# A change to a kernel

A Trainium2 kernel in raw Bass. Each change is traced through the code before it is run; then its result is given, and at the end why.

## The inputs

From the reference program:

~~~python
D_MODEL = 1024
BATCH = 1
SEQ = 256
DEPTH = 2
N_HEADS_A = 8
HEAD_DIM_A = 64
KV_LATENT = 256
IDX_HEADS = 8
IDX_DIM = 64
TOPK_MAX = 256
Q_BLOCK = 128
SSM_D_INNER = 1024
SSM_HEADS = 16
SSM_HEAD_DIM = SSM_D_INNER // SSM_HEADS
SSM_GROUPS = 2
SSM_STATE = 128
SSM_CONV = 4
SSM_CHUNK = 128
SC_WIDTH = D_MODEL
SC_CONV = 3
D_FF = -(-8 * D_MODEL // (3 * 256)) * 256
EPS = 1e-6
A_SIZES = (N_HEADS_A * HEAD_DIM_A, KV_LATENT, IDX_HEADS * IDX_DIM, IDX_DIM, IDX_HEADS)
B_SIZES = (SSM_D_INNER, SSM_D_INNER + 2 * SSM_GROUPS * SSM_STATE, SSM_HEADS)
D_IN_EVEN = sum(A_SIZES) + sum(B_SIZES)
D_OUT_EVEN = N_HEADS_A * HEAD_DIM_A + SSM_D_INNER
DEPTH_2 = 1
HEAD_DIM = 64
FOX_HEADS = 8
SWA_HEADS = 8
SWA_KV_HEADS = 2
SWA_GROUP = SWA_HEADS // SWA_KV_HEADS
WINDOW = 128
ROPE_THETA = 10000.0
N_GROUPS = 8
EXPERTS_PER_GROUP = 8
N_EXPERTS = N_GROUPS * EXPERTS_PER_GROUP
TOP_K = 2
D_EXPERT = D_MODEL // 2
MOE_BLOCK = 128
FOX_W = FOX_HEADS * HEAD_DIM
N_IN = sum(IN_SPLITS)
def setup_inputs(seed=0):
    out = dict(first_inputs(seed))
    for name, value in second_inputs(seed + 1).items():
        if name != "x":
            out[name + "_2"] = value
    return out
def setup_inputs(seed=0):
    import zlib
    import numpy as np
    out = dict(_drawn_inputs(seed))
    spreads = {}
    factors = {'l0_kv_norm': 5.283,
     'l1_ffn_norm': 3.944,
     'b_gate_2': 8.0,
     'attn_sinks_2': 5.156,
     'b_group_2': 8.0,
     'b_expert_2': 7.894,
     'l0_conv_b': 2.671,
     'l0_ssm_norm': 3.369}
    for name, (base, spread) in spreads.items():
        noise = np.random.default_rng([zlib.crc32(name.encode()), seed]).standard_normal(out[name].shape)
        drawn = base * np.exp(spread * noise) if base else spread * noise
        out[name] = __import__('jax').numpy.asarray(drawn.astype(out[name].dtype))
    for name, factor in factors.items():
        out[name] = (out[name] * factor).astype(out[name].dtype)
    return out
~~~

## The kernel

This version passes the check below. Parts that the changes do not touch are left out, as marked.

~~~python
from contextlib import ExitStack
import numpy as np
import concourse.bass as bass
from concourse import mybir
F32 = mybir.dt.float32
F32R = mybir.dt.float32r
I32 = mybir.dt.int32
ALU = mybir.AluOpType
ACT = mybir.ActivationFunctionType
AX_X = mybir.AxisListType.X
P = 128
T = 256
NT = T // P
D = 1024
KD = D // P
# ... lines 16 to 19 left out
DH = 64
# ... lines 21 to 26 left out
D_FF = 2816
N_MISC = LATENT + 8 + 16 + 2 * DH
NF = D_FF // P
# ... lines 30 to 37 left out
HI_SLOTS = 4
FFN_RING = 4
# ... lines 40 to 73 left out
        bank = self.cursor % 8
# ... lines 75 to 88 left out
        for name, before in pairs:
# ... lines 90 to 100 left out
    def bank(self, name):
        return self.place[name][0]
# ... lines 103 to 105 left out
        drainer, _, k = self.info[name]
        return self.sem[drainer], k
    def bank_free(self, name):
        before = self.place[name][1]
        if before is None or before not in self.info:
            return None
        return self.drained(before)
class WeightRing:
    def __init__(self, landed):
# ... lines 115 to 117 left out
        self.last = [None] * SLOTS
        self.unit = {}
    def add(self, name, n_dma, release, slot=None):
        if slot is None:
            slot, self.next = self.next % SLOTS, self.next + 1
        before = self.last[slot]
        self.dmas[slot] += n_dma
        self.unit[name] = (slot, before, 16 * self.dmas[slot])
        self.last[slot] = release
        return slot
    def slot(self, name):
        return self.unit[name][0]
    def landed(self, name):
        slot, _, value = self.unit[name]
        return self.landed_sem[slot], value
    def vacated(self, name):
        return self.unit[name][1]
class SplitOrder:
    def __init__(self, ring_plan, high, low):
        self.ring_plan, self.high_sem, self.low_sem = ring_plan, high, low
        self.unit = {}
    def add(self, name, words, release, at=None):
# ... lines 140 to 142 left out
        else:
            slot = None
            before = [u[3] for u in self.unit.values() if u[2] is None and u[1] < at + words and at < u[1] + u[4]]
        self.unit[name] = (len(self.unit) + 1, at, slot, release, words, [r for r in before if r])
    def high(self, name):
        return self.high_sem, self.unit[name][0]
    def low(self, name):
        return self.low_sem, self.unit[name][0]
    def vacated(self, name):
        last = {}
        for semaphore, value in self.unit[name][5]:
# ... lines 154 to 163 left out
def program(nc, d, out):
    with ExitStack() as ctx:
# ... lines 166 to 172 left out
        x = sb("x", [P, NT, D])
        norm_row = sb("norm_row", [P, D])
        stat = sb("stat", [P, STAT])
        w_router = sb("w_router", [P, KD, 72])
        with ExitStack() as float32_names:
            ring, xn, xnT, arena = [float32_names.enter_context(nc.sbuf_tensor(name, shape, F32)) for name, shape in (
                ("ring", [P, SLOTS, SLOT]), ("xn", [P, NT, D]), ("xnT", [P, KD, T]), ("arena", [P, ARENA]))]
        ring_r = [sb(f"ring_r{i}", [P, SLOT], F32R) for i in range(SLOTS)]
        stream_r, arena_r = sb("stream_r", [P, SLOT], F32R), sb("arena_r", [P, ARENA], F32R)
        xn_r, xnT_r = (stream_r[:, i * KD * T:(i + 1) * KD * T].rearrange("p (k t) -> p k t", k=KD) for i in range(2))
# ... lines 183 to 217 left out
        mix_hi = carve(12, T, of=arena_r)
# ... lines 219 to 225 left out
        z, convT = carve(NT, D), carve(NX, T)
# ... lines 227 to 245 left out
        sg_f, h_f, h_hi, h_lo = carve(2, T), carve(2, T), carve(2, T, of=arena_r), carve(2, T, of=arena_r)
# ... lines 247 to 251 left out
        HIGH = [ARENA - FFN_WORDS * (i + 1) for i in range(FFN_RING)]
# ... lines 253 to 260 left out
        first_squares, second_squares = (part(arena, squares_at + i * NT * D, (NT, D)) for i in range(2))
# ... lines 262 to 270 left out
        y_lo = carve(D, of=arena_r)
# ... lines 272 to 279 left out
        xg, y_hi = part(stream_r, KD * T, (KD, P)), part(stream_r, KD * T + KD * P, (D,))
# ... lines 281 to 291 left out
        psum = ctx.enter_context(nc.psum_tensor("psum", [P, 8, 512], F32))
        small_in, x_in, row_in, router_in = sem("small_in"), sem("x_in"), sem("row_in"), sem("router_in")
        router_gained = sem("router_gained")
        f_high, f_low, gain4_ready, ffn_scaled = sem("f_high"), sem("f_low"), sem("gain4_ready"), sem("ffn_scaled")
# ... lines 296 to 314 left out
        angles, sincos, roped = sem("angles"), sem("sincos"), sem("roped")
        sink_sub, sink_exp = sem("sink_sub"), sem("sink_exp")
        merged = sem("merged")
        ffn_in, ffn_silu, ffn_h, ffn_part = sem("ffn_in"), sem("ffn_silu"), sem("ffn_h"), sem("ffn_part")
        h_made, h_rounded, sc_split, y_high = sem("h_made"), sem("h_rounded"), sem("sc_split"), sem("y_high")
        z_silu, gates_ready = sem("z_silu"), sem("gates_ready")
        x_high, w_high, w_low = sem("x_high"), sem("w_high"), sem("w_low")
        x_final, scaled_ready = sem("x_final"), sem("scaled_ready")
        y_gated = sem("y_gated")
        r_sub, r_exp, r_gate, r_pass = sem("r_sub"), sem("r_exp"), sem("r_gate"), sem("r_pass")
        e_masked = sem("e_masked")
        x_rows, m_sel, m_xg, m_xg_hi, m_xg_lo = sem("x_rows"), sem("m_sel"), sem("m_xg"), sem("m_xg_hi"), sem("m_xg_lo")
        m_gate_mm, m_sel_turned, m_selT, m_gate = sem("m_gate_mm"), sem("m_sel_turned"), sem("m_selT"), sem("m_gate")
        m_hi, m_lo, m_unit, m_silu, m_h = sem("m_hi"), sem("m_lo"), sem("m_unit"), sem("m_silu"), sem("m_h")
        m_raw, m_fold, m_hT_hi, m_hT_lo = sem("m_raw"), sem("m_fold"), sem("m_hT_hi"), sem("m_hT_lo")
        m_y_hi, m_y_lo, m_sc, m_scd = sem("m_y_hi"), sem("m_y_lo"), sem("m_sc"), sem("m_scd")
        moe_done, out_ready, out_sent = sem("moe_done"), sem("out_ready"), sem("out_sent")
# ... lines 332 to 337 stand in the diff
        def plan_attention(kinds, others):
            items = [(kind, u) for kind in kinds for u in range(len(UNITS))]
            for t in range(len(items) + 3):
                if t < len(items):
                    kind, u = items[t]
                    if kind == "fox":
                        O.add(f"fox_b{u}", "dve")
                    O.add(f"{kind}_l{u}", "dve")
                for other in (others[t] if t < len(others) else ()):
                    O.add(*other)
                if 2 <= t < len(items) + 2:
                    kind, u = items[t - 2]
                    O.add(f"{kind}_t{u}", "act")
                if t >= 3:
                    kind, u = items[t - 3]
# ... lines 353 to 359 stand in the diff
            for b in range(2):
                O.hold(f"gu{n}_{b}")
            O.add(f"root{2 * n + 1}", "dve")
            plan_out(f"ffn{n}")
        plan_norm(0)
        for tc in range(NT):
            O.add(f"misc{tc}", "dve")
        O.add("ik", "act")
        for j in range(2):
            O.add(f"iq{j}", "act" if j == 0 else "dve")
        for u in range(len(UNITS)):
            O.add(f"il{u}", "act")
        for j in range(2):
            O.add(f"q{j}", "act")
        O.add("ckvT", "act")
        for j in range(NX // 2):
            O.add(f"xb{j}", "act")
# ... lines 377 to 390 left out
        O.claim_after(zip([f"out0_{tc}{h}" for tc, h in RES], ("mla_t4", "mla_o3", "mla_t5", "mla_o4")))
# ... lines 392 to 431 left out
        for tc, h in RES[:3]:
            O.add(f"out2_{tc}{h}", "dve")
        for tc, h in RES[:3]:
# ... lines 435 to 442 left out
        S = SplitOrder(W, w_high, w_low)
        for n, last, width, at in (("misc", "ik", N_MISC, HIGH_IN), ("iq", "iq1", 512, None), ("q", "q1", 512, None),
                                   ("xb0", "xb1", 512, HIGH_IN), ("kv", "v1", 0, None), ("xb1", "xb3", 512, None),
                                   ("xb2", "xb5", 512, HIGH_IN), ("z0", "z10", 512, None),
                                   ("z1", "z11", 512, None)):
# ... lines 448 to 454 left out
        def plan_rows(name, places):
            for i, at in enumerate(places):
# ... lines 457 to 461 left out
        def plan_ffn_weights(n):
            for j in range(NF):
                first = W.next
                slot = (first + j % FFN_RING) % SLOTS
                release = (ffn_part, n * (NF - 1) + j + 1) if j < NF - 1 else O.ready(f"ffn{n}_11")
                W.add(f"ffn{n}_{j}", 1, release, slot)
                S.add(f"ffn{n}_{j}", FFN_WORDS, release, FFN_HIGH[n][j % FFN_RING])
            FFN_SLOT[n] = [(W.next + b) % SLOTS for b in range(FFN_RING)]
            W.next += FFN_RING
# ... lines 471 to 476 left out
        for i, (n, last, width) in enumerate((("fq", "fq1", 512), ("fk", "fk1", 512), ("fv", "fv1", 512),
# ... lines 478 to 493 left out
        MOE_SLOT = [(W.next + u) % SLOTS for u in range(len(MOE))]
# ... lines 495 to 498 left out
        def bank(name):
            return psum[:, O.bank(name), :]
# ... lines 501 to 503 left out
        def high_half(name):
            _, at, slot, _, words, _ = S.unit[name]
# ... lines 506 to 514 left out
        def gain(n, k):
            return gain4[:, k:k + 1] if n == 4 else c(GAIN[n], k)
# ... lines 517 to 519 left out
        def hi_lo_passes(x_hi, x_lo, u_hi, u_lo):
            return ((x_hi, u_hi), (x_hi, u_lo), (x_lo, u_hi))
        PREFETCH = MOE[:SLOTS]
        @block.sync
        def _(sp):
# ... lines 525 to 536 left out
            def ffn(n, w):
                for j in range(FFN_RING):
                    load(f"ffn{n}_{j}", (ring[:, FFN_SLOT[n][j], 0:FFN_WORDS], w[j]))
                with sp.Fori(1, NF // FFN_RING) as i:
                    for b in range(FFN_RING):
                        sp.wait_ge(ffn_part, i * FFN_RING + (n * (NF - 1) + b - FFN_RING + 1))
                        sp.dma_start(ring[:, FFN_SLOT[n][b], 0:FFN_WORDS],
                                     w[bass.ds(i * FFN_RING + b, 1)].rearrange("a p n -> p (a n)")).then_inc(landed[FFN_SLOT[n][b]], 16)
                for j in range(NF // FFN_RING * FFN_RING, NF):
                    load(f"ffn{n}_{j}", (ring[:, FFN_SLOT[n][j % FFN_RING], 0:FFN_WORDS], w[j]))
# ... lines 547 to 560 left out
            ffn(0, d["ffn0"])
# ... lines 562 to 565 left out
            sp.dma_start(norm_row[:, :], d["final_norm"].to_broadcast([P, D])).then_inc(row_in, 16)
            ffn(1, d["ffn1"])
# ... lines 568 to 580 left out
            sp.dma_start(norm_row[:, :], d["moe_norm"].to_broadcast([P, D])).then_inc(row_in, 16)
# ... lines 582 to 584 left out
            for u, (kind, e) in enumerate(PREFETCH):
# ... lines 586 to 589 left out
            sp.dma_start(norm_row[:, :], d["final_norm2"].to_broadcast([P, D])).then_inc(row_in, 16)
# ... lines 591 to 597 left out
            def first_of_group(n, g8):
                for u, (kind, e) in enumerate(PREFETCH):
# ... lines 600 to 615 left out
        def _(pe):
# ... lines 617 to 621 left out
            def end(name, ins):
                seen[0] += 1
                assert O.ready(name)[1] == seen[0], name
                ins.then_inc(tile_ready, 1)
            def turn_rows(n, src, tc):
                for j in range(4):
                    for kk in range(2):
                        at = kk * T + tc * P
                        last = nc.tensor.transpose(bank(f"norm{n}_{j}")[:, at:at + P],
                                                   src[:, tc, (2 * j + kk) * P:(2 * j + kk + 1) * P], ident)
                    if tc == NT - 1:
                        end(f"norm{n}_{j}", last)
            def norm_T(n):
                for j in range(4):
                    begin(f"norm{n}_{j}")
                for tc in range(NT):
                    pe.wait_ge(xn_ready, tc + 1)
                    turn_rows(n, xn, tc)
# ... lines 640 to 646 stand in the diff
                        last = nc.tensor.transpose(bank(f"norm{n}_{k // 2}")[:, at:at + P], x[:, tc, k * P:(k + 1) * P], ident)
                        if tc == NT - 1 and k % 2 == 1:
                            end(f"norm{n}_{k // 2}", last)
            def normed(n):
                for j in (2, 3):
                    pe.wait_ge(*O.drained(f"norm{n}_{j}"))
            def halves(unit):
                pe.wait_ge(*S.low(unit))
                return high_half(unit), ring_r[W.slot(unit)]
            def project(dst, n_norm, u, columns_of, width=P):
                for k in range(KD):
                    for i, (a, w) in enumerate(hi_lo_passes(xnT_r, XN_LO[n_norm], *u)):
                        at = columns_of(k)
                        last = mm(dst, w[:, at:at + width], a[:, k, :], start=(k == 0 and i == 0),
                                  stop=(k == KD - 1 and i == 2))
                return last
            def project_pair(dst, n_norm, u, columns_of):
                for k in range(KD):
                    pe.wait_ge(f_low, n_norm * KD + k + 1)
                    for m in range(2):
                        for i, (a, w) in enumerate(hi_lo_passes(xnT_r, XN_LO[n_norm], *u)):
                            at = columns_of(k, m)
                            last = mm(dst[:, m * T:(m + 1) * T], w[:, at:at + P], a[:, k, :],
                                      start=(k == 0 and i == 0 and m == 0), stop=(k == KD - 1 and i == 2),
                                      skip_group_check=True)
# ... lines 672 to 683 left out
            def channels(name, unit, first, n_norm, count=2, n=512):
                u = halves(unit)
                begin(name)
                for m in range(count):
                    last = project(bank(name)[:, m * T:(m + 1) * T], n_norm, u, lambda k: k * n + (first + m) * P)
                end(name, last)
            def tokens(name, unit, tc, n_norm, width, n=512):
                u = halves(unit)
                begin(name)
                for k in range(KD):
                    for i, (a, w) in enumerate(hi_lo_passes(xnT_r, XN_LO[n_norm], *u)):
                        last = mm(bank(name)[:, 0:width], a[:, k, tc * P:(tc + 1) * P], w[:, k * n:k * n + width],
                                  start=(k == 0 and i == 0), stop=(k == KD - 1 and i == 2))
                end(name, last)
            def out_rows(name, src_hi, src_lo, n, ready=()):
                for tc, h in RES:
                    begin(f"{name}_{tc}{h}")
                for kc in range(4 * n):
# ... lines 702 to 715 stand in the diff
                tc, _, heads, wd = UNITS[u]
                name = f"fox_b{u}"
                begin(name)
                for i, h in enumerate(heads):
                    f0 = log_f[:, 0, h:h + 1].to_broadcast([P, P])
                    last = mm(bank(name)[:, i * wd:i * wd + P], f0, tri, start=True, stop=True)
                    if wd == T:
                        f1 = log_f[:, 1, h:h + 1].to_broadcast([P, P])
                        mm(bank(name)[:, i * wd + P:(i + 1) * wd], f0, ones, start=True, stop=False)
                        last = mm(bank(name)[:, i * wd + P:(i + 1) * wd], f1, tri, start=False, stop=True)
                end(name, last)
            OPERANDS = {
                "mla": (qT, lambda h: kT[:, h // 2, :], lambda h, s: v_tok[:, s, h * DH:(h + 1) * DH]),
                "fox": (qT, lambda h: kT[:, h // 2, :], lambda h, s: v_tok[:, s, h * DH:(h + 1) * DH]),
                "swa": (sqT, lambda h: skT[:, h // 4, :], lambda h, s: sv[:, s, (h // 4) * DH:(h // 4 + 1) * DH]),
            }
            def attention(kinds, others):
                def logits(kind, u):
# ... lines 734 to 737 left out
                    for i, h in enumerate(heads):
# ... lines 739 to 750 left out
                def mix(kind, u):
# ... lines 752 to 757 left out
                    for i, h in enumerate(heads):
# ... lines 759 to 770 left out
                    if t < len(others):
                        others[t]()
                    if 2 <= t < len(items) + 2:
                        turn(*items[t - 2])
                    if t >= 3:
                        mix(*items[t - 3])
            def ffn(n, before):
                residual_T(2 * n + 1, before)
                gu = [bank(f"gu{n}_{b}") for b in range(2)]
                for b in range(2):
                    begin(f"gu{n}_{b}")
                def unit(b, slot):
                    return arena_r[:, FFN_HIGH[n][b % FFN_RING]:][:, 0:FFN_WORDS], ring_r[slot]
                def gate_up(b, slot, m):
                    for k in range(KD):
                        for i, (a, w) in enumerate(hi_lo_passes(xnT_r, xn_lo_f, *unit(b, slot))):
                            last = mm(gu[b % 2][:, m * T:(m + 1) * T], w[:, (m * KD + k) * P:(m * KD + k + 1) * P],
# ... lines 788 to 804 stand in the diff
                pe.wait_ge(*S.low(f"ffn{n}_1"))
                spread_root(2 * n + 1)
                for m in range(2):
                    gate_up(1, s[1], m)
                for tc, h in RES:
                    begin(f"ffn{n}_{tc}{h}")
                pe.wait_ge(ffn_h, n * NF + 1)
                down(0, s[0], start=True)
                with pe.Fori(0, NF // FFN_RING) as i:
                    for b in range(1, FFN_RING + 1):
                        nxt = b + 1
                        slot = s[nxt % FFN_RING]
                        pe.wait_ge(w_low, i * FFN_RING + S.low(f"ffn{n}_{nxt}")[1])
                        for m in range(2):
                            gate_up(nxt, slot, m)
# ... lines 820 to 826 stand in the diff
                   start=True, stop=True)
            norm_T(0)
            for tc in range(NT):
                begin(f"misc{tc}")
            for k in range(KD):
                if k == 0:
                    pe.wait_ge(misc_low, 1)
                if k == KD // 2:
                    pe.wait_ge(*S.low("misc"))
                pe.wait_ge(f_low, k + 1)
                for tc in range(NT):
                    for i, (a, w) in enumerate(hi_lo_passes(xnT_r, xn_r, high_half("misc"), ring_r[W.slot("misc")])):
                        last = mm(bank(f"misc{tc}")[:, 0:280], a[:, k, tc * P:(tc + 1) * P], w[:, k * N_MISC:k * N_MISC + 280],
                                  start=(k == 0 and i == 0), stop=(k == KD - 1 and i == 2))
                    if k == KD - 1:
                        end(f"misc{tc}", last)
            begin("ik")
# ... lines 844 to 848 left out
            for u, (tc, _, heads, wd) in enumerate(UNITS):
                name = f"il{u}"
                begin(name)
                for i, h in enumerate(heads):
# ... lines 853 to 858 left out
            def keys_values():
# ... lines 860 to 863 left out
                for j in range(2):
                    begin(f"k{j}")
                    for m in range(2):
                        for kc in range(2):
                            last = mm(bank(f"k{j}")[:, m * T:(m + 1) * T], w_uk[:, kc, (2 * j + m) * P:(2 * j + m + 1) * P],
                                      ckvT[:, kc, :], start=(kc == 0), stop=(kc == 1))
                    end(f"k{j}", last)
                for s in range(NT):
                    begin(f"v{s}")
                    for kc in range(2):
                        last = mm(bank(f"v{s}"), ckvT[:, kc, s * P:(s + 1) * P], w_uv[:, kc, :],
                                  start=(kc == 0), stop=(kc == 1))
# ... lines 876 to 930 left out
                                 start=True, stop=True))
            def within(cc, g):
                name = f"y{cc}{g}"
                begin(name)
                for hq in (2 * g, 2 * g + 1):
                    pe.wait_ge(ssm_w, 4 * cc + hq + 1)
                    for i in range(4):
                        h = 4 * hq + i
                        last = mm(bank(name)[:, (h % 8) * DH:(h % 8 + 1) * DH], pT[:, hq % 2, i * P:(i + 1) * P],
                                  xdt[:, cc, h * DH:(h + 1) * DH], start=True, stop=True)
                    if hq % 2 == 0:
                        last.then_inc(ssm_y, 1)
                end(name, last)
            def across(g):
                pe.wait_ge(*O.drained(f"st{g}"))
                begin(f"yo{g}")
# ... lines 947 to 952 stand in the diff
                            at = kc % 4 * D + h * 512
# ... lines 954 to 962 stand in the diff
                out0_part(kc, mix_lo_1[:, kc, :], (tc,))
            def turn_group(g):
                pe.wait_ge(y_ready, 2 * g + 2)
                for j in (2 * g, 2 * g + 1):
                    name = f"yT{j}"
                    begin(name)
                    for kk in range(2):
                        for tc in range(NT):
                            at = kk * T + tc * P
                            last = nc.tensor.transpose(bank(name)[:, at:at + P],
                                                       y_tok[:, tc, (2 * j + kk) * P:(2 * j + kk + 1) * P], ident)
                    end(name, last)
            def channels_part(k):
                pe.wait_ge(y_low, k + 1)
                out0_part(4 + k, xnT_r[:, k, :])
            pe.wait_ge(*O.drained("mla_o3"))
# ... lines 979 to 1008 left out
            ffn(0, "out0")
# ... lines 1010 to 1022 left out
            out_rows("out1", lambda kc: sc_hi[:, kc, :], lambda kc: sc_lo[:, kc, :], 2,
                     [(sc_split, kc + 1) for kc in range(KD)])
            ffn(1, "out1")
# ... lines 1026 to 1075 left out
            def branch_half(n, j, m):
                name, first = f"{n}{j}", 0 if n == "pf" else 4
                u_hi, u_lo = halves(n)
# ... lines 1079 to 1081 left out
                for kc in range(4):
                    for i, (a, w) in enumerate(hi_lo_passes(mix_hi[:, first + kc, :], mix_lo_2[:, first + kc, :], u_hi, u_lo)):
                        last = mm(bank(name)[:, m * T:(m + 1) * T], w[:, kc * D + at:kc * D + at + P], a,
                                  start=(kc == 0 and i == 0), stop=(kc == 3 and i == 2))
# ... lines 1086 to 1105 left out
            def out2_part(tiles, chunks):
                for tc, h in tiles:
                    for kc in chunks:
                        u_hi, u_lo = halves(f"out2w{kc // 4}")
                        pe.wait_ge(merged, kc // 2 + 1)
                        at = kc % 4 * D + h * 512
                        for i, (a, b) in enumerate(hi_lo_passes(merged_hi[:, kc, :], merged_lo[:, kc, :], u_hi, u_lo)):
                            last = mm(bank(f"out2_{tc}{h}"), a[:, tc * P:(tc + 1) * P], b[:, at:at + 512],
                                      start=(kc == 0 and i == 0), stop=(kc == KD - 1 and i == 2))
# ... lines 1115 to 1132 left out
            for tc, h in RES:
                begin(f"out2_{tc}{h}")
            for kc in range(4):
                last = out2_part(RES, (kc,))
            last.then_inc(part_used, 1)
            out2_part(RES[:3], (4, 5, 6, 7))
            out2_part(RES[3:], (4, 5))
            for tc, h in RES[:3]:
                turn_added(tc, h)
            out2_part(RES[3:], (6, 7))
# ... lines 1143 to 1159 left out
            def expert_in(u, n):
# ... lines 1161 to 1165 left out
                u_hi, u_lo = w_hi[u % HI_SLOTS], ring_r[MOE_SLOT[u]]
                for k in range(KD):
                    for b in (u_hi, u_lo):
                        last = mm(dst, xg[:, k, :], b[:, k * D_EXPERT:(k + 1) * D_EXPERT], start=(k == 0 and b is u_hi),
                                  stop=(k == KD - 1 and b is u_lo))
# ... lines 1171 to 1183 left out
            def expert_out(u, n):
# ... lines 1185 to 1189 left out
                u_hi, u_lo = w_hi[u % HI_SLOTS], ring_r[MOE_SLOT[u]]
                for j in range(NE):
                    for b in (u_hi, u_lo):
                        for h in range(2):
                            last = mm(psum[:, Y_BANK[h], :], hT[:, e % 3, j, :], b[:, j * D + h * 512:j * D + (h + 1) * 512],
                                      start=(e == 0 and j == 0 and b is u_hi),
                                      stop=(e == PER_GROUP - 1 and j == NE - 1 and b is u_lo))
# ... lines 1197 to 1215 left out
            def send_back(n):
                pe.wait_ge(m_y_lo, n)
                for i, (tc, h) in enumerate(RES):
# ... lines 1219 to 1229 left out
            with pe.Fori(0, passes) as p:
                with pe.Fori(0, N_GROUPS) as g:
                    n = pe.snap(p * N_GROUPS + g)
                    pe.wait_ge(m_xg_lo, n + 1)
                    for u, (kind, e) in enumerate(MOE):
# ... lines 1235 to 1260 left out
        def _(act):
            A = nc.scalar.activation
            def square(n, source, dump=xn):
                for tc in range(NT):
                    act.wait_ge(*source(tc))
                    A(dump[:, tc, :], x[:, tc, :], ACT.Square, accum_out=ss[:, NORMS[n], tc:tc + 1]).then_inc(squares, 1)
            def added(name):
                return lambda tc: O.drained(f"{name}_{tc}1")
            def norm_T(n):
                for j in (0, 2):
                    act.wait_ge(*O.ready(f"norm{n}_{j}"))
                    for kk in range(2):
                        k = 2 * j + kk
                        last = A(xnT[:, k, :], bank(f"norm{n}_{j}")[:, kk * T:(kk + 1) * T], ACT.Copy, scale=c(GAIN[n], k))
                    last.then_inc(act_drained, 1)
            def norm_T_hi(n):
                for j in range(4):
# ... lines 1278 to 1285 stand in the diff
                    act.wait_ge(*release)
                hi = high_half(name)
                A(hi, ring[:, W.slot(name), 0:hi.shape[-1]], ACT.Copy).then_inc(w_high, 1)
            def copy(name, dst, width=512, func=ACT.Copy):
                act.wait_ge(*O.ready(name))
                src = bank(name)[:, 0:width]
                if len(dst.shape) == 3:
                    src = src.rearrange("p (a b) -> p a b", a=dst.shape[1])
                A(dst, src, func).then_inc(act_drained, 1)
            def nothing():
                pass
            def attention(kinds, others):
                def probs(kind, u):
                    K = KINDS[kind]
                    tc, at, heads, w = UNITS[u]
                    nh = len(heads)
                    act.wait_ge(logits_masked, K * NU + u + 1)
# ... lines 1303 to 1319 left out
            def first_hi(u):
                act.wait_ge(landed[MOE_SLOT[u]], MOE_BASE[u] + 16)
                A(w_hi[u], ring[:, MOE_SLOT[u], :], ACT.Copy).then_inc(m_hi, 1)
            def ffn(n, before, after):
                norm_T_hi(2 * n + 1)
                square(2 * n + 1, added(before))
                def silu(i, b):
                    act.wait_ge(ffn_scaled, i * FFN_RING + (n * NF + b + 1))
                    A(sg_f[:, b % 2, :], gate_n[:, b % 2, :], ACT.Silu).then_inc(ffn_silu, 1)
                with act.Fori(0, NF // FFN_RING) as i:
                    for b in range(FFN_RING):
                        nxt, slot = b + 2, FFN_SLOT[n][(b + 2) % FFN_RING]
                        act.wait_ge(landed[slot], i * 16 + W.landed(f"ffn{n}_{nxt}")[1])
                        A(arena_r[:, FFN_HIGH[n][nxt % FFN_RING]:][:, 0:FFN_WORDS], ring[:, slot, 0:FFN_WORDS],
                          ACT.Copy).then_inc(w_high, 1)
                        silu(i, b)
                silu(NF // FFN_RING, 0)
                split(after)
                silu(NF // FFN_RING, 1)
# ... lines 1339 to 1342 left out
            for i, done in enumerate((misc_high, w_high)):
                A(high_half("misc")[:, MISC_PART[i]], ring[:, W.slot("misc"), MISC_PART[i]], ACT.Copy).then_inc(done, 1)
# ... lines 1345 to 1362 left out
            for cc in range(2):
                last = A(ckvT[:, cc, :], bank("ckvT")[:, cc * T:(cc + 1) * T], ACT.Copy, scale=c("kv_norm", cc))
# ... lines 1365 to 1367 left out
            A(sp[:, 1, :], sp[:, 0, :], ACT.Exp, scale=-1.0).then_inc(sp_exp, 1)
# ... lines 1369 to 1376 left out
            for j in range(6):
# ... lines 1378 to 1380 left out
                A(xp[:, j % 2, :, 3:259], bank2(f"xb{j}"), ACT.Copy).then_inc(act_drained, 1)
# ... lines 1382 to 1416 left out
            def group_hi(g):
                for j in (2 * g, 2 * g + 1):
                    act.wait_ge(*O.ready(f"yT{j}"))
                    for kk in range(2):
                        k = 2 * j + kk
                        last = A(mix_hi[:, 4 + k, :], bank(f"yT{j}")[:, kk * T:(kk + 1) * T], ACT.Copy,
                                 scale=c("ssm_norm", k))
# ... lines 1424 to 1440 left out
            ffn(0, "out0", "l1_0")
# ... lines 1442 to 1451 left out
            ffn(1, "out1", "fq")
# ... lines 1453 to 1460 left out
            def scaled(name, tc, dst, a, b):
                return A(dst, bank(name)[:, a:b], ACT.Copy, scale=root12[:, tc:tc + 1])
# ... lines 1463 to 1473 left out
            A(f_u, f_tmp[:, 0, :], ACT.Exp, scale=-1.0).then_inc(f_exp, 1)
# ... lines 1475 to 1510 left out
            for tc, h in RES[:3]:
                name = f"norm5_{tc}{h}"
                act.wait_ge(*O.ready(name))
                A(xnT[:, 4 * h:4 * h + 4, tc * P:(tc + 1) * P], bank(name).rearrange("p (k t) -> p k t", k=4),
                  ACT.Copy).then_inc(act_drained, 1)
# ... lines 1516 to 1523 left out
            def split_hi(u, n):
# ... lines 1525 to 1527 left out
                A(w_hi[u % HI_SLOTS], ring[:, MOE_SLOT[at], :], ACT.Copy).then_inc(m_hi, 1)
            def gathered(n):
                act.wait_ge(m_xg, n + 1)
                A(xg[:, :, 0:CAP], psum[:, XG_BANK, :].rearrange("p (k c) -> p k c", k=KD), ACT.Copy).then_inc(m_xg_hi, 1)
            def selection(n):
                act.wait_ge(m_sel_turned, n + 1)
                A(sel_gT, psum[:, SMALL_BANK, 0:T], ACT.Copy).then_inc(m_selT, 1)
            with act.Fori(0, passes) as p:
                with act.Fori(0, N_GROUPS) as g:
                    n = act.snap(p * N_GROUPS + g)
                    for u, (kind, e) in enumerate(MOE):
                        if kind != "w2":
                            act.wait_ge(m_unit, n * NM + (u + 1))
                            A(h_raw[:, e % 2, 0 if kind == "w1" else 1, :], psum[:, H1_BANK if kind == "w1" else H3_BANK, :],
                              ACT.Copy).then_inc(m_raw, 1)
# ... lines 1543 to 1545 left out
                        if u in TURN_AT:
                            act.wait_ge(m_h, n * PER_GROUP + (TURN_AT[u] + 1))
                            A(hT[:, TURN_AT[u] % 3, :, 0:CAP], mid_e[:, :, :], ACT.Copy).then_inc(m_hT_hi, 1)
# ... lines 1549 to 1559 left out
                    for i in range(2):
                        A(y_hi[:, i * 512:(i + 1) * 512], psum[:, Y_BANK[i], :], ACT.Copy).then_inc(m_y_hi, 1)
# ... lines 1562 to 1568 left out
        def _(dve):
# ... lines 1570 to 1573 left out
                dve.wait_ge(*O.drained(name))
            def norm(n):
                for j in (1, 3):
                    dve.wait_ge(*O.ready(f"norm{n}_{j}"))
                    for kk in range(2):
                        k = 2 * j + kk
                        last = V.tensor_scalar(xnT[:, k, :], bank(f"norm{n}_{j}")[:, kk * T:(kk + 1) * T], c(GAIN[n], k),
                                               None, ALU.mult)
                    last.then_inc(dve_drained, 1)
            def split(name):
                dve.wait_ge(*S.high(name))
                hi, slot = high_half(name).bitcast(F32), W.slot(name)
                words = hi.shape[-1]
                V.tensor_tensor(ring_r[slot][:, 0:words], ring[:, slot, 0:words], hi, ALU.subtract).then_inc(w_low, 1)
            def norm_rows(n):
                for tc in range(NT):
                    dve.wait_ge(rstd_ready, tc + 1)
# ... lines 1591 to 1602 stand in the diff
                    V.engine_nop().then_inc(dve_drained, 1)
            def over_features(v):
                return v.unsqueeze(1).to_broadcast([P, 2, T])
            def scaled_norm(n, done, row):
                dve.wait_ge(row_in, row)
                for tc in range(NT):
                    dve.wait_ge(rstd_ready, NT * NORMS[n] + tc + 1)
                    V.scalar_tensor_tensor(x[:, tc, :], x[:, tc, :], rstd[:, NORMS[n], tc:tc + 1], norm_row[:, :],
# ... lines 1611 to 1617 stand in the diff
                    drain(tile, V.tensor_tensor(part_x, part_x, bank(tile), ALU.add))
            def copy(name, dst, width=512):
                dve.wait_ge(*O.ready(name))
                src = bank(name)[:, 0:width]
                if len(dst.shape) == 3:
                    src = src.rearrange("p (a b) -> p a b", a=dst.shape[1])
                drain(name, V.tensor_copy(dst, src))
            def log1p(u, tmp, dst):
                a, s, s2, q = (tmp[:, i, :] for i in range(4))
                step(V.tensor_scalar(a, u, 2.0, None, ALU.add))
                step(V.reciprocal(a, a))
                step(V.tensor_tensor(s, u, a, ALU.mult))
                step(V.tensor_tensor(s2, s, s, ALU.mult))
                step(V.tensor_scalar(q, s2, LOG1P[0], None, ALU.mult))
                for coef in LOG1P[1:]:
                    step(V.scalar_tensor_tensor(q, q, coef, s2, ALU.add, ALU.mult))
                step(V.scalar_tensor_tensor(q, q, 1.0, s, ALU.add, ALU.mult))
# ... lines 1635 to 1637 left out
            def attention(kinds, mask_of, dst_of, others=(), tiles=(), between=()):
                def masked(kind, u):
# ... lines 1640 to 1643 left out
                    if kind == "fox":
                        name = f"fox_b{u}"
                        dve.wait_ge(*O.ready(name))
                        for i, h in enumerate(heads):
# ... lines 1648 to 1675 left out
                def mixed(kind, u):
# ... lines 1677 to 1680 left out
                    hi, lo = (v[a:a + DH, heads[0] // 2:heads[0] // 2 + nh, tc * P:(tc + 1) * P] for v in dst_of[kind])
                    src = bank(name)[a:a + DH, 0:nh * P].rearrange("p (a b) -> p a b", a=nh)
                    step(V.tensor_copy(hi, src))
                    drain(name, V.tensor_tensor(lo, src, hi.bitcast(F32), ALU.subtract))
# ... lines 1685 to 1698 left out
            def ffn(n, after):
# ... lines 1700 to 1702 left out
                def hidden(i, b):
                    j, b = i * FFN_RING + (n * NF + b + 1), b % 2
# ... lines 1705 to 1711 left out
                    V.tensor_copy(h_hi[:, b, :], h_f[:, b, :]).then_inc(h_rounded, 1)
                    dve.wait_ge(h_rounded, j)
                    V.tensor_tensor(h_lo[:, b, :], h_f[:, b, :], h_hi[:, b, :].bitcast(F32), ALU.subtract).then_inc(ffn_h, 1)
                with dve.Fori(0, NF // FFN_RING) as i:
                    for b in range(FFN_RING):
                        nxt, slot = b + 2, FFN_SLOT[n][(b + 2) % FFN_RING]
                        hidden(i, b)
                        dve.wait_ge(w_high, i * FFN_RING + S.high(f"ffn{n}_{nxt}")[1])
                        V.tensor_tensor(ring_r[slot][:, 0:FFN_WORDS], ring[:, slot, 0:FFN_WORDS],
                                        arena_r[:, FFN_HIGH[n][nxt % FFN_RING]:][:, 0:FFN_WORDS].bitcast(F32),
                                        ALU.subtract).then_inc(w_low, 1)
                hidden(NF // FFN_RING, 0)
                split(after)
                hidden(NF // FFN_RING, 1)
# ... lines 1726 to 1754 left out
            for u, (tc, _, heads, w) in enumerate(UNITS):
                dve.wait_ge(*O.drained(f"il{u}"))
                for i, h in enumerate(heads):
# ... lines 1758 to 1814 left out
            attention(["mla"], {"mla": lambda tc: sel_mask[:, tc, 0:(T if tc else P)]},
                      {"mla": (mix_hi[:, 0:4, :], mix_lo_1)},
# ... lines 1817 to 1843 left out
            def group_lo(g):
                for j in (2 * g, 2 * g + 1):
                    dve.wait_ge(y_high, j + 1)
                    for kk in range(2):
                        k = 2 * j + kk
                        V.scalar_tensor_tensor(xnT_r[:, k, :], bank(f"yT{j}")[:, kk * T:(kk + 1) * T], c("ssm_norm", k),
                                               mix_hi[:, 4 + k, :].bitcast(F32), ALU.mult, ALU.subtract).then_inc(y_low, 1)
# ... lines 1851 to 1876 left out
            ffn(0, "l1_0")
# ... lines 1878 to 1904 left out
            ffn(1, "fq")
# ... lines 1906 to 1965 left out
            attention(["fox", "swa"], {"fox": lambda tc: causal_mask[tc], "swa": lambda tc: window_mask[tc]},
                      {"fox": (mix_hi[:, 0:4, :], mix_lo_2[:, 0:4, :]), "swa": (mix_hi[:, 4:8, :], mix_lo_2[:, 4:8, :])},
# ... lines 1968 to 2004 left out
            for tc, h in RES[:3]:
# ... lines 2006 to 2083 left out
            def add_back(n):
                for i, (tc, h) in enumerate(RES):
# ... lines 2086 to 2088 left out
            with dve.Fori(0, passes) as p:
# ... lines 2090 to 2094 left out
                with dve.Fori(0, N_GROUPS) as g:
                    n = dve.snap(p * N_GROUPS + g)
                    for u, (kind, e) in enumerate(MOE):
# ... lines 2098 to 2139 left out
        def _(pool):
# ... lines 2141 to 2145 left out
            def norm(n):
                for tc in range(NT):
                    r = NORMS[n]
                    pool.wait_ge(squares, NT * r + tc + 1)
                    inverse_root(ss[:, r, tc:tc + 1], mean[:, r, tc:tc + 1], rstd[:, r, tc:tc + 1], D, rstd_ready)
            def attention(kind):
                K = KINDS[kind]
                for u, (tc, at, heads, w) in enumerate(UNITS):
# ... lines 2154 to 2160 left out
            norm(0)
# ... lines 2162 to 2205 left out
            norm(1)
            norm(2)
            norm(3)
            norm("first")
            norm(4)
# ... lines 2211 to 2230 left out
            norm(5)
            pool.wait_ge(moe_done, 1)
            norm("last")
# ... lines 2234 to 2236 left out
def layout(i):
    def by_partition(w):
        return w.reshape(-1, P, w.shape[-1]).transpose(1, 0, 2).reshape(P, -1)
    def chunked(w):
        return w.reshape(KD, P, NF, P).transpose(2, 1, 0, 3).reshape(NF, P, KD * P)
    def ffn_units(gate, up, down):
        return np.concatenate([chunked(gate), chunked(up), down.reshape(NF, P, D)], axis=2)
# ... lines 2244 to 2253 left out
    q, kk = np.arange(P)[:, None], np.arange(P)[None, :]
    neg = np.float32(NEG)
    causal = np.where(kk <= q, np.float32(0), neg)
    parts = {
        "ident": q == kk, "tri": q <= kk, "strict": q < kk, "ones": np.ones((P, P)), "open": np.zeros((P, P)),
        "causal": causal, "band": np.where(kk > q, np.float32(0), neg), "causal2": causal, "causal_t": causal.T,
# ... lines 2260 to 2274 left out
    for name, (at, width) in AT.items():
# ... lines 2276 to 2278 left out
    return {
# ... lines 2280 to 2293 left out
        "final_norm": i["final_norm"].reshape(1, D),
# ... lines 2295 to 2298 left out
        "moe_norm": i["ffn_norm_2"].reshape(1, D),
        "final_norm2": i["final_norm_2"].reshape(1, D),
        "w1": experts(i["w1_2"][0]), "w3": experts(i["w3_2"][0]), "w2": experts(i["w2_2"][0]),
    }
def kernel(**inputs):
# ... lines 2304 to 2310 left out
    out = nc.dram_tensor("out", (T, D), F32, kind="ExternalOutput").ap()
    program(nc, d, out)
    r = run_bass_kernel_spmd(nc, [{f"in_{name}": arrays[name] for name in IN_NAMES}], core_ids=[0])
    return np.asarray(r.results[0]["out"]).reshape(1, T, D)
~~~

## The check

Each version is built for the chip and then run in the instruction-level simulator with its race detector on. The run must end, and the outputs must be finite and agree with the reference within bounds. A version can fail by a data race, a semaphore race, a deadlock, NaN or inf, wrong values, a read of memory that it has not written, or a refusal by the build. The simulator fills memory that was never written with NaN and refuses most reads of bytes that still belong to an earlier tile. The race detector takes semaphore waits and drains, with what follows from them, as order. Queue order serves between TensorE's matmuls and transposes, except in the row-tile case below; on another engine it does not order a compute instruction's write after an earlier compute instruction's read, whatever the distance. It also counts as data races, when nothing orders them, two engines on one PSUM bank and 32-partition quadrant, reads included; two matmuls from different row tiles of one tiling mode into one bank and quadrant; and two Pool instructions in which different Q7 cores both read or both write the same 16 partitions, the cores being counted from each operand's start partition. A wait on an engine's compute instruction covers its earlier compute instructions. Most reads of SBUF or PSUM bytes last written under another tensor's name are refused, padding included.

## Change 1, to the kernel above

~~~diff
--- before.py
+++ after.py
@@ -332,6 +332,7 @@
         O = PsumOrder(tile_ready, act_drained, dve_drained)
         SPLIT_NORMS = {0, 1, 2, 3, 4}
         RES = [(tc, h) for tc in range(NT) for h in range(2)]
+        BY_HALF = [(tc, h) for h in range(2) for tc in range(NT)]
         def plan_norm(n):
             for j in range(4):
                 O.add(f"norm{n}_{j}", "dve" if n in SPLIT_NORMS or j % 2 else "act")
@@ -353,7 +354,7 @@
                     O.add(f"{kind}_o{u}", "dve")
         Z_TILES = [f"z{tc}{h}" for h in range(2) for tc in range(NT)]
         def plan_out(name):
-            for tc, h in RES:
+            for tc, h in BY_HALF:
                 O.add(f"{name}_{tc}{h}", "dve")
         def plan_ffn(n):
             plan_norm(2 * n + 1)
@@ -640,7 +641,7 @@
             def residual_T(n, name):
                 for j in range(4):
                     begin(f"norm{n}_{j}")
-                for tc, h in RES:
+                for tc, h in BY_HALF:
                     pe.wait_ge(*O.drained(f"{name}_{tc}{h}"))
                     for k in range(4 * h, 4 * h + 4):
                         at = k % 2 * T + tc * P
@@ -702,14 +703,20 @@
                     u_hi, u_lo = halves(f"{name}w{kc // 4}")
                     if ready:
                         pe.wait_ge(*ready[kc])
+                    if kc == 4 * n - 1:
+                        for tc, h in BY_HALF:
+                            at = kc % 4 * D + h * 512
+                            for i, (a, b) in enumerate(hi_lo_passes(src_hi(kc), src_lo(kc), u_hi, u_lo)):
+                                last = mm(bank(f"{name}_{tc}{h}"), a[:, tc * P:(tc + 1) * P], b[:, at:at + 512],
+                                          start=False, stop=(i == 2))
+                            end(f"{name}_{tc}{h}", last)
+                        continue
                     for tc in range(NT):
                         for i, (a, b) in enumerate(hi_lo_passes(src_hi(kc), src_lo(kc), u_hi, u_lo)):
                             for h in range(2):
                                 at = kc % 4 * D + h * 512
                                 last = mm(bank(f"{name}_{tc}{h}"), a[:, tc * P:(tc + 1) * P], b[:, at:at + 512],
-                                          start=(kc == 0 and i == 0), stop=(kc == 4 * n - 1 and i == 2))
-                                if kc == 4 * n - 1 and i == 2:
-                                    end(f"{name}_{tc}{h}", last)
+                                          start=(kc == 0 and i == 0), stop=False)
                     if kc % 4 == 3 and kc < 4 * n - 1:
                         last.then_inc(part_used, 1)
             def forget_sums(u):
@@ -788,17 +795,20 @@
                                       a[:, k, :], start=(k == 0 and i == 0), stop=(k == KD - 1 and i == 2))
                     if m == 1:
                         last.then_inc(ffn_in, 1)
-                def down(b, slot, start=False, stop=False):
+                def down(b, slot, start=False):
                     for tc in range(NT):
                         for i, (a, w) in enumerate(hi_lo_passes(h_hi, h_lo, *unit(b, slot))):
                             for h in range(2):
                                 last = mm(bank(f"ffn{n}_{tc}{h}"), a[:, b % 2, tc * P:(tc + 1) * P],
                                           w[:, 2048 + h * 512:2560 + h * 512], start=(start and i == 0),
-                                          stop=(stop and i == 2), skip_group_check=True)
-                                if stop and i == 2:
-                                    end(f"ffn{n}_{tc}{h}", last)
-                    if not stop:
-                        last.then_inc(ffn_part, 1)
+                                          stop=False, skip_group_check=True)
+                    last.then_inc(ffn_part, 1)
+                def down_last(b, slot):
+                    for tc, h in BY_HALF:
+                        for i, (a, w) in enumerate(hi_lo_passes(h_hi, h_lo, *unit(b, slot))):
+                            last = mm(bank(f"ffn{n}_{tc}{h}"), a[:, b % 2, tc * P:(tc + 1) * P],
+                                      w[:, 2048 + h * 512:2560 + h * 512], start=False, stop=(i == 2), skip_group_check=True)
+                        end(f"ffn{n}_{tc}{h}", last)
                 s = FFN_SLOT[n]
                 pe.wait_ge(*S.low(f"ffn{n}_0"))
                 project_pair(gu[0], 2 * n + 1, unit(0, s[0]), lambda k, m: (m * KD + k) * P).then_inc(ffn_in, 1)
@@ -820,7 +830,7 @@
                         pe.wait_ge(ffn_h, i * FFN_RING + (n * NF + b + 1))
                         down(b, s[b % FFN_RING])
                 pe.wait_ge(ffn_h, (n + 1) * NF)
-                down(NF - 1, s[(NF - 1) % FFN_RING], stop=True)
+                down_last(NF - 1, s[(NF - 1) % FFN_RING])
             pe.wait_ge(small_in, 16)
             for _ in range(5):
                 mm(bank("ik").rearrange("p (a b) -> p a b", a=4), ident, ident.unsqueeze(1).to_broadcast([P, 4, P]),
@@ -947,6 +957,14 @@
                 end(f"yo{g}", mm(bank(f"yo{g}"), convT[:, 10 + g, P:T], state[:, g, :], start=True, stop=True))
             def out0_part(kc, lo, tokens_of=range(NT)):
                 u_hi, u_lo = halves(f"out0w{kc // 4}")
+                if kc == 11:
+                    for tc, h in BY_HALF:
+                        at = kc % 4 * D + h * 512
+                        for i, (a, b) in enumerate(hi_lo_passes(mix_hi[:, kc, :], lo, u_hi, u_lo)):
+                            last = mm(bank(f"out0_{tc}{h}"), a[:, tc * P:(tc + 1) * P], b[:, at:at + 512],
+                                      start=False, stop=(i == 2))
+                        end(f"out0_{tc}{h}", last)
+                    return
                 for tc in tokens_of:
                     for i, (a, b) in enumerate(hi_lo_passes(mix_hi[:, kc, :], lo, u_hi, u_lo)):
                         for h in range(2):
@@ -954,9 +972,7 @@
                             if kc == 0 and i == 0:
                                 begin(f"out0_{tc}{h}")
                             last = mm(bank(f"out0_{tc}{h}"), a[:, tc * P:(tc + 1) * P], b[:, at:at + 512],
-                                      start=(kc == 0 and i == 0), stop=(kc == 11 and i == 2))
-                            if kc == 11 and i == 2:
-                                end(f"out0_{tc}{h}", last)
+                                      start=(kc == 0 and i == 0), stop=False)
                 if kc in (3, 7) and tc == NT - 1:
                     last.then_inc(part_used, 1)
             def heads_part(kc, tc):
@@ -1278,8 +1294,8 @@
                     act.wait_ge(*O.ready(f"norm{n}_{j}"))
                     for kk in range(2):
                         k = 2 * j + kk
-                        last = A(xnT_r[:, k, :], bank(f"norm{n}_{j}")[:, kk * T:(kk + 1) * T], ACT.Copy, scale=gain(n, k))
-                    last.then_inc(x_high, 1)
+                        A(xnT_r[:, k, :], bank(f"norm{n}_{j}")[:, kk * T:(kk + 1) * T], ACT.Copy,
+                          scale=gain(n, k)).then_inc(x_high, 1)
             def split(name):
                 act.wait_ge(*W.landed(name))
                 for release in S.vacated(name):
@@ -1591,12 +1607,12 @@
                     V.tensor_scalar(xn[:, tc, :], x[:, tc, :], rstd[:, NORMS[n], tc:tc + 1], None,
                                     ALU.mult).then_inc(xn_ready, 1)
             def norm_lo(n, pairs=range(4)):
-                if n in (0, 4):
+                if n == 0:
                     dve.wait_ge(*O.ready(f"norm{n}_3"))
                 for j in pairs:
-                    dve.wait_ge(x_high, 4 * n + j + 1)
                     for kk in range(2):
                         k = 2 * j + kk
+                        dve.wait_ge(x_high, KD * n + k + 1)
                         V.scalar_tensor_tensor(XN_LO[n][:, k, :], bank(f"norm{n}_{j}")[:, kk * T:(kk + 1) * T], gain(n, k),
                                                xnT_r[:, k, :].bitcast(F32), ALU.mult, ALU.subtract).then_inc(f_low, 1)
                     dve.wait_ge(f_low, n * KD + 2 * j + 2)
@@ -1611,7 +1627,7 @@
                                            ALU.mult, ALU.mult).then_inc(done, 1)
                     dve.wait_ge(done, tc + 1)
             def add_out(name):
-                for tc, h in RES:
+                for tc, h in BY_HALF:
                     tile = f"{name}_{tc}{h}"
                     dve.wait_ge(*O.ready(tile))
                     part_x = x[:, tc, h * 512:(h + 1) * 512]
~~~

### Trace

1. Hunks in order.
- `BY_HALF` is (0,0),(1,0),(0,1),(1,1).
- `plan_out` registers tiles in that order, so it changes bank choice, `tile_ready` numbers and `dve_drained` numbers.
- `residual_T` transposes in that order.
- `out_rows`: the last chunk finishes tile by tile.
- `down` loses `stop`; `down_last` finishes the ffn tiles one by one.
- The last call becomes `down_last(NF - 1, ...)`.
- `out0_part`: kc 11 finishes tile by tile, and the general loop has `stop=False`.
- `norm_T_hi`: `x_high` is raised once per k instead of once per pair.
- `norm_lo`: the wait is per k, and the `norm4_3` ready wait goes.
- `add_out` walks `BY_HALF`.

2. Does the renumbering of `tile_ready` agree with issue order? `end` asserts `O.ready(name)[1] == seen[0]`. `plan_out` adds 00, 10, 01, 11. `out_rows` at kc 7, `down_last`, and `out0_part` at kc 11 each call `end` in 00, 10, 01, 11. These agree wherever the tiles are planned by `plan_out`. The planning of out0 lies in left-out lines; only its `claim_after` line is printed, and it names tiles rather than positions. How `claim_after` treats the swapped banks is not printed, so nothing is concluded from it.

3. Does DVE drain in the planned order? `add_out` goes 00, 10, 01, 11, so `dve_drained` for `ffn0_10` precedes `ffn0_01`, as planned. `residual_T` on PE waits `O.drained` in the same order. ACT's `added(name)` waits on `{name}_01` for tc 0 and `{name}_11` for tc 1. Those are third and fourth. The third implies the first, so x[:, 0, :] is complete. No cycle: PE ends all four tiles without waiting for their drains.

4. Do the transposes close their tiles in order? With h=0, (0,0) writes k 0 to 3 at tc 0. Then (1,0) ends `norm_0` at k=1 and `norm_1` at k=3. With h=1, (1,1) ends `norm_2` and `norm_3`. The planned order is 0, 1, 2, 3. Good. Each bank receives 2·256 = 512 columns, one full bank.

5. Are the accumulation flags intact? `out_rows` has n=2, so kc runs 0 to 7. The start is at kc 0, and kc 7 uses `start=False`, with stop on its third pass. The `continue` skips the `part_used` increment, but that line needs `kc < 4 * n - 1`, so kc 7 never raised it. At kc 11 in `out0_part` the early return skips `kc in (3, 7)`, likewise harmless; `channels_part(7)` calls it with all tokens, so both tc are covered. `down_last` visits the same three pairs per tile. Only the order among tiles changes.

6. Is `ffn_part` count preserved? Previously `down` with `stop=True` raised nothing. For each n it was raised NF−1 = 21 times: `down(0)` plus 5 trips of 4. Now `down(0)` plus 20 gives 21 again, and `down_last` raises none. `n * (NF - 1)` on sync still fits. The release of the last ffn unit is `O.ready(f"ffn{n}_11")`, and 11 is still the last tile ended.

7. Do the new `x_high` counts agree? `norm_T_hi` raises 8 per norm. `norm_lo` waits for `KD * n + k + 1`. For n=1, k=0 the wait is 9; k=1 waits 10; n=4, k=7 waits 40. With norms 0 to 4 each raising 8 in order, the numbers fit. Uses of `norm_T_hi(0)` and `(4)` lie in left-out lines; `norm_T_hi(1)` and `(3)` are printed, in `ffn`. The wait values themselves cause no hang on the printed lines.

8. What does the dropped wait for n=4 leave? DVE at k reads bank `norm4_{j}` after `x_high` ≥ 33 + k, and ACT raised that after `act.wait_ge(*O.ready(f"norm{n}_{j}"))`. So the PE write of that bank is complete first. Data order of that bank holds through ACT.

9. What does a half-pair wait leave open between ACT and DVE? Take n=1, j=0. Both k=0 and k=1 lie in one bank: `bank(f"norm{n}_{j}")[:, kk * T:(kk + 1) * T]`, columns 0:256 and 256:512, on all 128 partitions.
ACT issues A(k=0) with `.then_inc(x_high, 1)`, giving 9, then A(k=1), which reads columns 256:512 of the same bank. Nothing makes A(k=1) wait for DVE.
DVE waits `dve.wait_ge(x_high, KD * n + k + 1)`, which is 9 for k=0, then `scalar_tensor_tensor` reads columns 0:256 of that bank. At that moment A(k=1) may be in flight.
The earlier code raised `x_high` after the second activation only, and waited `4 * n + j + 1` = 5. Both ACT reads of the bank were then finished before DVE's first.

10. Are disjoint columns or two reads an excuse? The Trainium skill's PSUM page states that a ScalarE read and a VectorE read of one bank × quadrant collide, including at disjoint columns, and that readers then mostly get wrong data. The check also counts reads. So the pair A(k=2j+1) against the DVE instruction for k=2j is unordered and conflicting. It recurs for each j: n=1, j=3 has DVE wait 15 while A(k=7), which raises 16, still reads bank `norm1_3`.

11. Could another wait order them? On DVE, before k=0 only `x_high` ≥ 9 stands for n=1. A(k=1) raises 10, and that wait comes only before DVE's k=1. For n=0 the extra wait is on PE's `norm0_3`, which says nothing about ACT's second read. In the other direction A(k=1) has no wait on `f_low`. `xnT_r[:, k, :]` itself is well ordered, since DVE reads only the k already written. So only the bank is at fault, and nothing printed closes it.

12. Weighing: tile reordering, counts and flags hold on the printed lines, with out0's `claim_after` not fully visible. The split of `x_high` into halves lets ACT and DVE read one PSUM bank and quadrant with nothing between them. In timing it is natural too: ACT goes straight on to k=1 as DVE is released for k=0. The forecast is a data race reported as a PSUM bank conflict, first at the earliest norm that uses `norm_T_hi` with `norm_lo`.

Verdict before the run: it fails with a data race (chance of passing: 6 in 100).

### Result

The version failed with a data race.

~~~text
PsumBankConflict: PSUM bank conflict (core 0): DVE READ(psum) and the earlier Activation READ(psum) both use PSUM bank 0, partitions 0-31, and nothing orders them: the earlier instruction is Activation instruction #7 and engine DVE is only synchronized with Activation instructions through #6.
Prior Instruction I-5645 : ACT Activation out=[dt.float32r@stream_r_set+2304:[[4096, 128], [1, 256]]] in=[dt.float32@psum_set+256:[[4096, 128], [1, 256]], 0, dt.float32@small_set+137:[[1630, 128], [1, 1]], 0] func=ActivationFunctionType.Copy  update:S[x_high]++1
Current Instruction I-6585 : DVE TensorScalarPtr wait:S[x_high]>=1 out=[dt.float32r@stream_r_set:[[4096, 128], [1, 256]]] in=[dt.float32@psum_set:[[4096, 128], [1, 256]], dt.float32@small_set+136:[[1630, 128], [1, 1]], dt.float32@stream_r_set+2048:[[4096, 128], [1, 256]]] op0=AluOpType.mult reverse0=False op1=AluOpType.subtract reverse1=False apply_transpose=False is_tensor_scalar_addr=False is_scalar_tensor_tensor=True is_tensor_tensor_scan=False negate_second_output=False  update:S[f_low]++1
~~~

## Trying a fix

Step 9 found it, and step 11 named norm 0: I-6585 is DVE's `scalar_tensor_tensor` for k=0, released by `x_high` ≥ 1, and I-5645, Activation #7, is the k=1 copy at `psum_set+256`. The repair tried here orders both copies of a pair before DVE's first read.

~~~diff
--- before.py
+++ after.py
@@ -1611,7 +1611,7 @@
                     dve.wait_ge(*O.ready(f"norm{n}_3"))
                 for j in pairs:
+                    dve.wait_ge(x_high, KD * n + 2 * j + 2)
                     for kk in range(2):
                         k = 2 * j + kk
-                        dve.wait_ge(x_high, KD * n + k + 1)
                         V.scalar_tensor_tensor(XN_LO[n][:, k, :], bank(f"norm{n}_{j}")[:, kk * T:(kk + 1) * T], gain(n, k),
                                                xnT_r[:, k, :].bitcast(F32), ALU.mult, ALU.subtract).then_inc(f_low, 1)
~~~

With eight raises per norm, `KD * n + 2 * j + 2` is exactly the second activation of pair j, so neither ACT read of the bank remains open; for n=0, j=0 the wait is 2. No count exceeds what ACT raises and no new wait cycle appears. The risks are left-out users of `x_high`, the dropped wait on `norm4_3`, and out0's unprinted planning, any of which the early race could have hidden. A pass is still the likelier outcome. Chance of passing: 76 in 100.

The patched version passed the check.

The pass confirms that the wait for the pair's second raise orders both ACT reads before DVE's, and that no count hangs; it was not run on a chip. This is a cure. It gives up the per-k release of DVE, though ACT keeps its eight raises per norm, the odd ones now awaited by no printed line. "No count exceeds what ACT raises" rested on left-out calls for norms 0, 2 and 4.

## Why change 1 failed

The deciding rule is in the check and on the Trainium skill's PSUM page: two engines on one bank and quadrant conflict, reads and disjoint columns included.

Before the change `last.then_inc(x_high, 1)` stood after the second activation and DVE waited `4 * n + j + 1`, so both ACT reads of the bank had ended.

A chip would be harmed if the reads overlap: that page measured ScalarE-read with VectorE-read raising `PSUM_COLLISION` and mostly wrong data. This kernel on a chip is not run.

The trace in hindsight. The forecast was right. Step 9 decided it, with step 10 for the rule and step 11 for the absence of another wait. Step 9 worked the case for n=1; the run met the same pair first at n=0, whose ACT call is in left-out lines.

Step 2 left open the out0 planning and `claim_after`. The patched version keeps the `BY_HALF` order and passes, which closes that for the simulator. It also keeps the dropped `norm4_3` wait of step 8, the `stop` changes of step 5 and the `ffn_part` count of step 6. The trace named no second fault, and the run showed none.

To carry over. When a semaphore that hands a PSUM bank from one engine to another is split into finer increments, check whether the first engine still has an access to that same bank and 32-partition quadrant after the new increment that nothing orders against the second engine's access, reads of other columns included.
